# Ordering of the short-convolution buffers on VectorE in the even layer's input projection

A Trainium2 kernel in raw Bass, reviewed for correctness before it was run.

## The reference

~~~python
import jax, jax.numpy as jnp
from jax import lax
import numpy as np
D_MODEL = 2048
BATCH = 1
SEQ = 256
DEPTH = 2
DEC_BATCH = 8
DEC_SEQ = 1
PAST_LEN = 2048
PAGE_SIZE = 128
N_EVEN = (DEPTH + 1) // 2
N_ODD = DEPTH // 2
EPS = 1e-6
NEG_INF = -1e30
A_HEADS = 16
A_KV_HEADS = 4
A_GROUP = A_HEADS // A_KV_HEADS
HEAD_DIM = 64
A_WIDTH = A_HEADS * HEAD_DIM
A_KV_WIDTH = A_KV_HEADS * HEAD_DIM
WINDOW = 128
SWA_BLOCK = 128
ROPE_THETA = 10000.0
CONV_DIM = D_MODEL // 2
CONV_W = 3
GLA_HEADS = 4
GLA_WIDTH = D_MODEL // 2
GLA_DV = GLA_WIDTH // GLA_HEADS
GLA_DK = GLA_DV // 2
GLA_K_WIDTH = GLA_HEADS * GLA_DK
GLA_RANK = 16
GLA_TAU = 16.0
GLA_CHUNK = 64
POOL_DIM = D_MODEL // 2
POOL_WINDOWS = (2, 4, 8, 16)
POOL_GROUPS = 4
POOL_GDIM = POOL_DIM // POOL_GROUPS
POOL_BUF = 15
D_FF = -(-8 * D_MODEL // (3 * 256)) * 256
EVEN_IN = A_WIDTH + 2 * A_KV_WIDTH + 3 * CONV_DIM
EVEN_OUT = A_WIDTH + CONV_DIM
ODD_IN = 2 * GLA_K_WIDTH + 2 * GLA_WIDTH + GLA_RANK + POOL_DIM
ODD_OUT = GLA_WIDTH + POOL_DIM
kernel_name = 'hybrid_swa_conv_gla_pool_decode_step'
def rms_norm(x, g):
    x32 = x.astype(jnp.float32)
    y = x32 * lax.rsqrt(jnp.mean(x32 * x32, axis=-1, keepdims=True) + EPS)
    return (y * g.astype(jnp.float32)).astype(x.dtype)
def rope(x, pos):
    half = HEAD_DIM // 2
    inv = jnp.power(ROPE_THETA, -jnp.arange(half, dtype=jnp.float32) / half)
    ang = pos.astype(jnp.float32)[:, None] * inv[None, :]
    cos = jnp.cos(ang)[:, None, :]
    sin = jnp.sin(ang)[:, None, :]
    x32 = x.astype(jnp.float32)
    x1, x2 = x32[..., :half], x32[..., half:]
    return jnp.concatenate([x1 * cos - x2 * sin, x2 * cos + x1 * sin], axis=-1).astype(x.dtype)
def sink_attention(q, k, v, mask, sinks):
    s = jnp.einsum('...qhgd,...khd->...hgqk', q, k).astype(jnp.float32) * (HEAD_DIM ** -0.5)
    s = jnp.where(mask[..., None, None, :, :], s, NEG_INF)
    sink = sinks.astype(jnp.float32).reshape(A_KV_HEADS, A_GROUP, 1, 1)
    m = jnp.maximum(jnp.max(s, axis=-1, keepdims=True), sink)
    p = jnp.exp(s - m)
    p = p / (jnp.sum(p, axis=-1, keepdims=True) + jnp.exp(sink - m))
    return jnp.einsum('...hgqk,...khd->...qhgd', p.astype(v.dtype), v)
def swa_prompt(q, k, v, sinks):
    B, T = q.shape[:2]
    nb = T // SWA_BLOCK
    qb = q.reshape(B, nb, SWA_BLOCK, A_KV_HEADS, A_GROUP, HEAD_DIM)
    def band(a):
        ab = a.reshape(B, nb, SWA_BLOCK, A_KV_HEADS, HEAD_DIM)
        prev = jnp.concatenate([jnp.zeros_like(ab[:, :1]), ab[:, :-1]], axis=1)
        return jnp.concatenate([prev, ab], axis=2)
    kb, vb = band(k), band(v)
    qpos = jnp.arange(nb)[:, None] * SWA_BLOCK + jnp.arange(SWA_BLOCK)[None, :]
    kpos = (jnp.arange(nb)[:, None] - 1) * SWA_BLOCK + jnp.arange(2 * SWA_BLOCK)[None, :]
    diff = qpos[:, :, None] - kpos[:, None, :]
    mask = (diff >= 0) & (diff <= WINDOW) & (kpos[:, None, :] >= 0)
    o = sink_attention(qb, kb, vb, mask, sinks)
    return o.reshape(B, T, A_WIDTH)
def swa_sample(q, k_new, v_new, k_cache, v_cache, sinks):
    B, Ts = q.shape[:2]
    Lc = k_cache.shape[1]
    keys = jnp.concatenate([k_cache.astype(k_new.dtype), k_new], axis=1)
    vals = jnp.concatenate([v_cache.astype(v_new.dtype), v_new], axis=1)
    qpos = PAST_LEN + jnp.arange(Ts)
    kpos = jnp.concatenate([PAST_LEN - Lc + jnp.arange(Lc), qpos])
    diff = qpos[:, None] - kpos[None, :]
    mask = (diff >= 0) & (diff <= WINDOW)
    qg = q.reshape(B, Ts, A_KV_HEADS, A_GROUP, HEAD_DIM)
    o = sink_attention(qg, keys, vals, mask, sinks)
    return o.reshape(B, Ts, A_WIDTH), keys[:, -Lc:], vals[:, -Lc:]
def short_conv(u, prev, w):
    T = u.shape[1]
    ext = jnp.concatenate([prev.astype(u.dtype), u], axis=1)
    y = ext[:, 0:T] * w[0]
    for j in range(1, CONV_W):
        y = y + ext[:, j:j + T] * w[j]
    return y, ext[:, -(CONV_W - 1):]
def pool_mix(u, prev, n_prev, w_pool, scale):
    B, T, _ = u.shape
    ext_raw = jnp.concatenate([prev.astype(u.dtype), u], axis=1)
    ext = ext_raw.astype(jnp.float32)
    cs = jnp.concatenate([jnp.zeros((B, 1, POOL_DIM), jnp.float32), jnp.cumsum(ext, axis=1)], axis=1)
    t_idx = jnp.arange(T)
    outs = []
    for g, w in enumerate(POOL_WINDOWS):
        lo, hi = g * POOL_GDIM, (g + 1) * POOL_GDIM
        s = cs[:, POOL_BUF + 1:POOL_BUF + 1 + T, lo:hi] - cs[:, POOL_BUF + 1 - w:POOL_BUF + 1 - w + T, lo:hi]
        cnt = jnp.minimum(w, n_prev + t_idx + 1).astype(jnp.float32)
        outs.append(s / cnt[None, :, None] - ext[:, POOL_BUF:, lo:hi])
    d = jnp.stack(outs, axis=2).astype(u.dtype)
    y = jnp.einsum('btgc,gcd->btgd', d, w_pool).reshape(B, T, POOL_DIM) * scale
    return y, ext_raw[:, -POOL_BUF:]
def gla_chunked(q, k, v, gk, s0):
    B, T, H, DK = q.shape
    DV = v.shape[-1]
    C = GLA_CHUNK
    N = T // C
    q, k, gk = (a.reshape(B, N, C, H, DK) for a in (q, k, gk))
    v = v.reshape(B, N, C, H, DV)
    b = jnp.cumsum(gk, axis=2)
    b_last = b[:, :, -1:]
    qd = q * jnp.exp(b)
    kd = k * jnp.exp(-b)
    att = jnp.einsum('bnchd,bnjhd->bnhcj', qd, kd)
    att = jnp.where(jnp.tril(jnp.ones((C, C), dtype=bool)), att, 0.0)
    o_intra = jnp.einsum('bnhcj,bnjhe->bnche', att, v)
    delta = jnp.einsum('bnjhd,bnjhe->bnhde', k * jnp.exp(b_last - b), v)
    decay = jnp.exp(b_last[:, :, 0])
    def step(S, xs):
        dec, dl = xs
        return dec[..., None] * S + dl, S
    s_final, s_starts = lax.scan(step, s0, (decay.swapaxes(0, 1), delta.swapaxes(0, 1)))
    o_inter = jnp.einsum('bnchd,bnhde->bnche', qd, s_starts.swapaxes(0, 1))
    return (o_intra + o_inter).reshape(B, T, H, DV), s_final
def gla_recurrent(q, k, v, gk, s0):
    def step(S, xs):
        qt, kt, vt, gt = xs
        S = jnp.exp(gt)[..., None] * S + kt[..., :, None] * vt[..., None, :]
        return S, jnp.einsum('bhd,bhde->bhe', qt, S)
    s_final, o = lax.scan(step, s0, tuple(a.swapaxes(0, 1) for a in (q, k, v, gk)))
    return o.swapaxes(0, 1), s_final
def gla_mixer(zq, zk, zv, zg, zr, s0, w_alpha_up, b_alpha, out_gain, chunked):
    B, T, _ = zq.shape
    q = zq.reshape(B, T, GLA_HEADS, GLA_DK).astype(jnp.float32) * (GLA_DK ** -0.5)
    k = zk.reshape(B, T, GLA_HEADS, GLA_DK).astype(jnp.float32)
    v = zv.reshape(B, T, GLA_HEADS, GLA_DV).astype(jnp.float32)
    gk = jax.nn.log_sigmoid((zr @ w_alpha_up + b_alpha).astype(jnp.float32)) / GLA_TAU
    gk = gk.reshape(B, T, GLA_HEADS, GLA_DK)
    fn = gla_chunked if chunked else gla_recurrent
    o, s = fn(q, k, v, gk, s0.astype(jnp.float32))
    o = rms_norm(o, out_gain).reshape(B, T, GLA_WIDTH).astype(zv.dtype) * jax.nn.silu(zg)
    return o, s.astype(s0.dtype)
def mixer_even(h, pos, k_cache, v_cache, conv_prev, cache_len, w_in, w_out, q_gain, k_gain, sinks, conv_w, is_prompt):
    B, T, _ = h.shape
    z = h @ w_in
    zq, zk, zv, zb, zc, zh = jnp.split(z, [A_WIDTH, A_WIDTH + A_KV_WIDTH, A_WIDTH + 2 * A_KV_WIDTH,
                                          A_WIDTH + 2 * A_KV_WIDTH + CONV_DIM,
                                          A_WIDTH + 2 * A_KV_WIDTH + 2 * CONV_DIM], axis=-1)
    q = rope(rms_norm(zq.reshape(B, T, A_HEADS, HEAD_DIM), q_gain), pos)
    k = rope(rms_norm(zk.reshape(B, T, A_KV_HEADS, HEAD_DIM), k_gain), pos)
    v = zv.reshape(B, T, A_KV_HEADS, HEAD_DIM)
    if is_prompt:
        attn = swa_prompt(q, k, v, sinks)
        new_k, new_v = k[:, -cache_len:], v[:, -cache_len:]
    else:
        attn, new_k, new_v = swa_sample(q, k, v, k_cache, v_cache, sinks)
    conv_y, new_conv = short_conv(zc * zh, conv_prev, conv_w)
    y = jnp.concatenate([attn, zb * conv_y], axis=-1) @ w_out
    return y, new_k, new_v, new_conv
def mixer_odd(h, gla_s0, pool_prev, pool_prev_valid, w_in, w_out, w_alpha_up, b_alpha, gla_gain, w_pool, pool_scale, is_prompt):
    z = h @ w_in
    o1 = GLA_K_WIDTH
    o2 = o1 + GLA_K_WIDTH
    o3 = o2 + GLA_WIDTH
    o4 = o3 + GLA_WIDTH
    o5 = o4 + GLA_RANK
    zq, zk, zv, zg, zr, zp = jnp.split(z, [o1, o2, o3, o4, o5], axis=-1)
    oc, new_s = gla_mixer(zq, zk, zv, zg, zr, gla_s0, w_alpha_up, b_alpha, gla_gain, is_prompt)
    od, new_pool = pool_mix(zp, pool_prev, pool_prev_valid, w_pool, pool_scale)
    y = jnp.concatenate([oc, od], axis=-1) @ w_out
    return y, new_s, new_pool
def swiglu(x, wg, wu, wd):
    return (jax.nn.silu(x @ wg) * (x @ wu)) @ wd
def run_trunk(x, pos, k_cache, v_cache, conv_st, gla_st, pool_st, pool_prev_valid, cache_len, prm, is_prompt):
    nk_l, nv_l, nc_l, ng_l, np_l = [], [], [], [], []
    for layer in range(DEPTH):
        i = layer // 2
        h = rms_norm(x, prm['norm_mix'][layer])
        if layer % 2 == 0:
            kc = None if is_prompt else k_cache[i]
            vc = None if is_prompt else v_cache[i]
            y, nk, nv, nc = mixer_even(h, pos, kc, vc, conv_st[i], cache_len,
                                       prm['w_in_even'][i], prm['w_out_even'][i], prm['q_norm'][i],
                                       prm['k_norm'][i], prm['attn_sinks'][i], prm['conv_w'][i], is_prompt)
            nk_l.append(nk)
            nv_l.append(nv)
            nc_l.append(nc)
        else:
            y, ns, npool = mixer_odd(h, gla_st[i], pool_st[i], pool_prev_valid,
                                     prm['w_in_odd'][i], prm['w_out_odd'][i], prm['w_alpha_up'][i],
                                     prm['b_alpha'][i], prm['gla_out_norm'][i], prm['w_pool'][i],
                                     prm['pool_scale'][i], is_prompt)
            ng_l.append(ns)
            np_l.append(npool)
        x = x + y
        x = x + swiglu(rms_norm(x, prm['norm_ffn'][layer]), prm['w_gate'][layer], prm['w_up'][layer], prm['w_down'][layer])
    return x, jnp.stack(nk_l), jnp.stack(nv_l), jnp.stack(nc_l), jnp.stack(ng_l), jnp.stack(np_l)
def setup_inputs(seed: int = 0) -> dict:
    key = jax.random.key(seed)
    ks = jax.random.split(key, 26)
    f32 = jnp.float32
    def nrm(k, shape, scale):
        return jax.random.normal(k, shape, f32) * scale
    lc = min(WINDOW, PAST_LEN)
    return {
        'x_prompt': nrm(ks[0], (BATCH, SEQ, D_MODEL), 1.0),
        'x_sample': nrm(ks[1], (DEC_BATCH, DEC_SEQ, D_MODEL), 1.0),
        'cache_swa_k': nrm(ks[2], (N_EVEN, DEC_BATCH, lc, A_KV_HEADS, HEAD_DIM), 1.0),
        'cache_swa_v': nrm(ks[3], (N_EVEN, DEC_BATCH, lc, A_KV_HEADS, HEAD_DIM), 1.0),
        'state_conv': nrm(ks[4], (N_EVEN, DEC_BATCH, CONV_W - 1, CONV_DIM), 1.0),
        'state_gla': nrm(ks[5], (N_ODD, DEC_BATCH, GLA_HEADS, GLA_DK, GLA_DV), 2.0),
        'state_pool': nrm(ks[6], (N_ODD, DEC_BATCH, POOL_BUF, POOL_DIM), 1.0),
        'norm_mix': 1.0 + nrm(ks[7], (DEPTH, D_MODEL), 0.05),
        'norm_ffn': 1.0 + nrm(ks[8], (DEPTH, D_MODEL), 0.05),
        'w_in_even': nrm(ks[9], (N_EVEN, D_MODEL, EVEN_IN), D_MODEL ** -0.5),
        'w_out_even': nrm(ks[10], (N_EVEN, EVEN_OUT, D_MODEL), EVEN_OUT ** -0.5),
        'q_norm': 1.0 + nrm(ks[11], (N_EVEN, HEAD_DIM), 0.05),
        'k_norm': 1.0 + nrm(ks[12], (N_EVEN, HEAD_DIM), 0.05),
        'attn_sinks': nrm(ks[13], (N_EVEN, A_HEADS), 0.5),
        'conv_w': nrm(ks[14], (N_EVEN, CONV_W, CONV_DIM), CONV_W ** -0.5),
        'w_in_odd': nrm(ks[15], (N_ODD, D_MODEL, ODD_IN), D_MODEL ** -0.5),
        'w_out_odd': nrm(ks[16], (N_ODD, ODD_OUT, D_MODEL), ODD_OUT ** -0.5),
        'w_alpha_up': nrm(ks[17], (N_ODD, GLA_RANK, GLA_K_WIDTH), GLA_RANK ** -0.5),
        'b_alpha': nrm(ks[18], (N_ODD, GLA_K_WIDTH), 0.1),
        'gla_out_norm': 1.0 + nrm(ks[19], (N_ODD, GLA_DV), 0.05),
        'w_pool': nrm(ks[20], (N_ODD, POOL_GROUPS, POOL_GDIM, POOL_GDIM), POOL_GDIM ** -0.5),
        'pool_scale': 1.0 + nrm(ks[21], (N_ODD, POOL_DIM), 0.1),
        'w_gate': nrm(ks[22], (DEPTH, D_MODEL, D_FF), D_MODEL ** -0.5),
        'w_up': nrm(ks[23], (DEPTH, D_MODEL, D_FF), D_MODEL ** -0.5),
        'w_down': nrm(ks[24], (DEPTH, D_FF, D_MODEL), D_FF ** -0.5),
    }
def reference(x_prompt, x_sample, cache_swa_k, cache_swa_v, state_conv, state_gla, state_pool,
              norm_mix, norm_ffn, w_in_even, w_out_even, q_norm, k_norm, attn_sinks, conv_w,
              w_in_odd, w_out_odd, w_alpha_up, b_alpha, gla_out_norm, w_pool, pool_scale,
              w_gate, w_up, w_down):
    prm = {'norm_mix': norm_mix, 'norm_ffn': norm_ffn, 'w_in_even': w_in_even, 'w_out_even': w_out_even,
           'q_norm': q_norm, 'k_norm': k_norm, 'attn_sinks': attn_sinks, 'conv_w': conv_w,
           'w_in_odd': w_in_odd, 'w_out_odd': w_out_odd, 'w_alpha_up': w_alpha_up, 'b_alpha': b_alpha,
           'gla_out_norm': gla_out_norm, 'w_pool': w_pool, 'pool_scale': pool_scale,
           'w_gate': w_gate, 'w_up': w_up, 'w_down': w_down}
    cache_len = cache_swa_k.shape[2]
    B, T = x_prompt.shape[:2]
    dt = x_prompt.dtype
    zero_conv = jnp.zeros((N_EVEN, B, CONV_W - 1, CONV_DIM), dt)
    zero_gla = jnp.zeros((N_ODD, B, GLA_HEADS, GLA_DK, GLA_DV), dt)
    zero_pool = jnp.zeros((N_ODD, B, POOL_BUF, POOL_DIM), dt)
    y_prompt, pk, pv, pc, pg, pp = run_trunk(x_prompt, jnp.arange(T), None, None, zero_conv, zero_gla, zero_pool,
                                             0, cache_len, prm, True)
    y_sample, sk, sv, sc, sg, sp = run_trunk(x_sample, PAST_LEN + jnp.arange(x_sample.shape[1]),
                                             cache_swa_k, cache_swa_v, state_conv, state_gla, state_pool,
                                             min(POOL_BUF, PAST_LEN), cache_len, prm, False)
    return (y_prompt, y_sample, pk, pv, pc, pg, pp, sk, sv, sc, sg, sp)
_drawn_inputs = setup_inputs
def setup_inputs(seed=0):
    import zlib
    import numpy as np
    out = dict(_drawn_inputs(seed))
    spreads = {}
    factors = {'q_norm': 8.0, 'attn_sinks': 8.0, 'gla_out_norm': 3.978}
    for name, (base, spread) in spreads.items():
        noise = np.random.default_rng([zlib.crc32(name.encode()), seed]).standard_normal(out[name].shape)
        drawn = base * np.exp(spread * noise) if base else spread * noise
        out[name] = __import__('jax').numpy.asarray(drawn.astype(out[name].dtype))
    for name, factor in factors.items():
        out[name] = (out[name] * factor).astype(out[name].dtype)
    return out
~~~

## The kernel before

This version failed with a data race:

~~~text
RaceCondition: Single-core race (core 0)
WRITE(gbuf_58) without proper synchronization with prior op READ(gbuf_58) which is DVE instruction #220, but this WRITE is only synchronized with DVE instructions through #218.
Prior Instruction I-15720 : DVE TensorTensor wait:S[conv_h]>=1 out=[dt.float32r@hl_56_set+2112:[[11616, 128], [1, 1056]]] in=[dt.float32@gbuf_58_set:[[1056, 128], [1, 1056]], dt.float32@hh_55_set+2112:[[11616, 128], [1, 1056]]] op=AluOpType.subtract  update:S[conv_l]++1
Current Instruction I-15726 : DVE TensorTensor wait:S[tile_done]>=19 out=[dt.float32@gbuf_58_set:[[1056, 128], [1, 264]]] in=[dt.float32@ps_set:[[4096, 128], [1, 264]], dt.float32@rstd_60_set:[[264, 128], [1, 264]]] op=AluOpType.mult  update:S[evac_t]++1
~~~

Parts that the change does not touch are left out, as marked.

~~~python
from contextlib import ExitStack
import numpy as np
import concourse.bass as bass
from concourse import mybir
F32 = mybir.dt.float32
F32R = mybir.dt.float32r
BF16 = mybir.dt.bfloat16
I32 = mybir.dt.int32
ALU = mybir.AluOpType
ACT = mybir.ActivationFunctionType
AX = mybir.AxisListType.X
P = 128
D = 2048
TP, NB = 256, 8
T = TP + NB
KC = D // P
FF = 5632
FC = FF // P
HD, NH, NKV, GRP = 64, 16, 4, 4
PAST = 2048
EPS = 1e-6
GH, GDK, GDV = 4, 128, 256
CH = 64
NCH = TP // CH
WIN = (2, 4, 8, 16)
PB = 15
COLS = 512
RING = 4
AHEAD = 3
IN_UNITS = KC // 2
EVEN_GROUPS = 9
ATT = 32
U_EVEN = 0
U_OUT_E = U_EVEN + EVEN_GROUPS * IN_UNITS
U_FFN0 = U_OUT_E + 4 * IN_UNITS
GU_ITERS = FF // COLS
DN_UNITS = FC // 2
U_DN0 = U_FFN0 + GU_ITERS * 2 * IN_UNITS
U_ODD = U_DN0 + 4 * DN_UNITS
U_OUT_O = U_ODD + 8 * IN_UNITS + 2
U_FFN1 = U_OUT_O + 4 * IN_UNITS
U_DN1 = U_FFN1 + GU_ITERS * 2 * IN_UNITS
U_END = U_DN1 + 4 * DN_UNITS
G_EVEN = 0
G_OUT_E = G_EVEN + EVEN_GROUPS
G_FFN0 = G_OUT_E + 4
G_DN0 = G_FFN0 + 2 * GU_ITERS
G_ODD = G_DN0 + 4
G_OUT_O = G_ODD + 9
G_FFN1 = G_OUT_O + 4
G_DN1 = G_FFN1 + 2 * GU_ITERS
V_MIX, V_FFN, V_CONV, V_PSC, V_BAL, V_GLA, V_Q, V_K = 0, 32, 64, 88, 96, 100, 102, 103
NVEC = 104
C_ID, C_BLK, C_ROT, C_COS, C_SIN, C_MASK, C_TRI, C_CNT = 0, 128, 256, 384, 648, 912, 1168, 1232
C_ROW = C_CNT + 4 * 16
C_ALL = C_ROW + NB
K3 = 72
OUT_E_ORDER = (4, 5, 6, 0, 1, 2, 3, 7)
ATTN_UNITS = (3, 4, 5, 6)
OUT_O_ORDER = (4, 5, 6, 7, 0, 1, 2, 3)
ZR = 3072
ODD_COLS = (0, None, 512, 1024, 1536, 3088, 3600, 2048, 2560)
ODD_FIRST = (0, 8, 10, 18, 26, 34, 42, 50, 58)
# ... lines 64 to 92 left out
def decoder_step(nc, a, o):
# ... lines 94 to 97 left out
    with ctx:
        def sem(name):
            return ctx.enter_context(nc.semaphore(name))
# ... lines 101 to 188 left out
        ps = ctx.enter_context(nc.psum_tensor("ps", [P, 8, 512], F32))
# ... lines 190 to 251 left out
        conv_h = sem("conv_h")
        conv_l = sem("conv_l")
        gk_ps = sem("gk_ps")
        zb_ok = sem("zb_ok")
# ... lines 256 to 423 left out
        def _(pe):
# ... lines 425 to 583 left out
            def out_proj(U, G, order, tiles, even):
                with pe.Fori(0, 2, 1) as i:
                    for h in range(2):
                        for j in range(IN_UNITS):
# ... lines 588 to 591 left out
                            if even and h == 0 and j in (0, 2):
                                pe.wait_ge(conv_l, 1 + j // 2)
                            if even and h == 0 and j == 3:
                                pe.wait_ge(o_done, 5)
# ... lines 596 to 745 left out
            for q, (col, s0) in enumerate(zip(ODD_COLS, ODD_FIRST)):
                G = G_ODD + q
# ... lines 748 to 1040 left out
                        to = oF[:, 2 * h:2 * h + 2, 0:TP].rearrange("p e (q r c) -> p e q r c", q=2, r=2)
                        for r, bank in ((0, 4), (1, 7)):
                            ins = act.activation(to[:, :, :, r, :], ps[:, bank, 0:TP].rearrange("p (e q c) -> p e q c", e=2, q=2), ACT.Copy)
                        ins.then_inc(go_ok, 1)
                        act.wait_ge(st_ok, h + 1)
                        act.dma_start(o_gp[0, 0, h], st[:, h % 2, 3, :]).then_inc(d_go[h % 2], 16)
                if s == 40:
                    act.wait_ge(d_go[0], 32)
                    act.wait_ge(d_go[1], 32)
                    act.wait_ge(go_ps, 4)
                    act.dma_start(wpool[:, :, :], a["w_pool"][0].rearrange("g (k p) n -> p (g k) n", p=P)).then_inc(d_wp, 16)
                if s >= 38 and s % 2 == 0 and (s - 38) // 2 < NB:
                    key_rows((s - 38) // 2)
                if 0 <= s - 41 < 16:
                    q = s - 41
                    act.wait_ge(sg_ok, q + 1)
                    act.dma_start(gla_o[:, q // 2, 2 * (q % 2):2 * (q % 2) + 2, :], sgl[:, q % 4, :, :]).then_inc(d_gso[q % 4], 16)
                if 0 <= s - 42 < 12:
                    dec_load(s - 42 + 4)
                for half in range(2):
                    if s == 42 + 8 * half:
                        pool_rows(half)
                    if 44 + 8 * half <= s < 48 + 8 * half:
                        c = 4 * half + s - 44 - 8 * half
                        act.wait_ge(pm_ps, c + 1)
                        act.activation(yh[:, 8 + c, :], ps[:, 4, 0:T], ACT.Copy,
                                       scale=vec[:, V_PSC + c:V_PSC + c + 1]).then_inc(pmh, 1)
                if s == 56:
                    act.wait_ge(so_ps, 16)
                    own(act.activation(oF[:, :, TP:T], ps[:, 7, 0:64].rearrange("p (c b) -> p c b", c=8), ACT.Copy))
                if s == 57:
                    act.wait_ge(kd_ok, 1)
                    act.activation(sq4, oF[:, 0:4, :], ACT.Square)
                    act.activation(acc4, oF[:, 4:8, :], ACT.Square).then_inc(osq, 1)
                if s in (57, 65):
                    act.wait_ge(evac_g, G_ODD + 8 + (s - 57) // 8)
                    act.activation(gbuf[:, :, :], gbuf[:, :, :], ACT.Silu).then_inc(sg_silu, 1)
                for half in range(2):
                    if s == (62, 65)[half]:
                        act.wait_ge(oc_ok, half + 1)
                        act.activation(yh[:, 4 * half:4 * half + 4, :], oF[:, 4 * half:4 * half + 4, :], ACT.Copy).then_inc(och, 1)
                if s == 58:
                    act.wait_ge(oss, 1)
                    inverse_root(vf[:, :, :], ubuf[:, :, :], ps[:, 4:8, 0:T], GDV).then_inc(ostd, 1)
            out_proj(U_OUT_O, G_OUT_O, 3, V_FFN + KC, False)
            act.wait_ge(d_go[0], 32)
            act.wait_ge(d_go[1], 32)
            act.wait_ge(d_gso[0], 64)
            act.wait_ge(d_gso[1], 64)
            act.wait_ge(d_gso[2], 64)
            act.wait_ge(d_gso[3], 64)
            ffn(1, U_FFN1, G_FFN1, 3)
            act.wait_ge(d_out, 16 * 4)
            act.wait_ge(d_ct, 32)
            act.wait_ge(d_go[0], 32)
            act.wait_ge(d_go[1], 32)
            act.wait_ge(d_pt[0], 32)
            act.wait_ge(d_pt[1], 32)
            act.wait_ge(d_y[0], 32)
            act.wait_ge(d_y[1], 16)
            act.wait_ge(d_gso[0], 64)
            act.wait_ge(d_gso[1], 64)
            act.wait_ge(d_gso[2], 64)
            act.wait_ge(d_gso[3], 64)
        @block.vector
        def _(dve):
            steps = [0]
            def own(ins):
                steps[0] += 1
                ins.then_inc(dv, 1)
                dve.wait_ge(dv, steps[0])
            def head_lo(p):
                dve.wait_ge(xh_done, p + 1)
                for c in (2 * p, 2 * p + 1):
                    ins = dve.scalar_tensor_tensor(xl[c], x[:, c, :], vec[:, V_MIX + c:V_MIX + c + 1], xh[c].bitcast(F32),
                                                   ALU.mult, ALU.subtract)
                ins.then_inc(xl_done, 1)
            def norm_rest(r, c0, base):
                dve.wait_ge(xh_done, r + 5)
                for c in range(c0, c0 + 4):
                    ins = dve.scalar_tensor_tensor(xl[c], x[:, c, :], vec[:, base + c:base + c + 1], xh[c].bitcast(F32),
                                                   ALU.mult, ALU.subtract)
                ins.then_inc(xl_done, 1)
            def sum_squares(m):
                dve.wait_ge(acc_done, 3 * m + 3)
                own(dve.tensor_tensor(acc4[:, 0:2, :], acc4[:, 0:2, :], acc4[:, 2:4, :], ALU.add))
                dve.tensor_tensor(acc4[:, 0, :], acc4[:, 0, :], acc4[:, 1, :], ALU.add).then_inc(acc_sum, 1)
            def add_head():
                dve.wait_ge(sq_done, 4)
                dve.tensor_tensor(gbuf[:, :, :], gbuf[:, :, :], ubuf[:, :, :], ALU.add).then_inc(acc_done, 1)
                dve.wait_ge(acc_done, 2)
                dve.tensor_tensor(acc4, acc4, gbuf[:, :, :], ALU.add).then_inc(acc_done, 1)
                sum_squares(0)
            def add_squares(m, g):
                dve.wait_ge(sq_done, 4 * m + g + 1)
                if g > 1:
                    dve.wait_ge(acc_done, 3 * m + g - 1)
                dve.tensor_tensor(acc4, acc4, sq4, ALU.add).then_inc(acc_done, 1)
                if g == 3:
                    sum_squares(m)
            def refine(r, v, scratch, out):
                own(dve.tensor_tensor(scratch, r, r, ALU.mult))
                own(dve.scalar_tensor_tensor(scratch, scratch, -0.5, v, ALU.mult, ALU.mult))
                return dve.scalar_tensor_tensor(out, scratch, 1.5, r, ALU.add, ALU.mult)
            def norm_factor(m):
                dve.wait_ge(std_done, m + 1)
                refine(seed[:, :], acc4[:, 0, :], acc4[:, 1, :], rstd[:, :]).then_inc(rstd_done, 1)
                dve.wait_ge(rstd_done, m + 1)
            def take(G, dst, scale, tiles=4, done=None, bank=0):
                for t in range(tiles):
                    if t == 3:
                        dve.wait_ge(units_done, done)
                    else:
                        dve.wait_ge(tile_done, take.tiles + t + 1)
                    ins = dve.tensor_tensor(dst(t), ps[:, bank + t, 0:T], scale, ALU.mult)
                    ins.then_inc(evac_g if t == tiles - 1 else evac_t, 1)
                if tiles == 4:
                    take.tiles += 3
            take.tiles = 0
            for p in range(AHEAD):
                head_lo(p)
                split_lo(dve, p)
            def pair(i):
                q, p = divmod(i, 2)
                return q, p, P * (q + 1)
            def row_max(i, h):
                q, p, nk = pair(i)
                kv = 2 * p + h
                b = 24 * h
                mask = cst[:, C_MASK + 2 * P - nk:C_MASK + 2 * P].unsqueeze(1).broadcast_to([P, GRP, nk])
                dve.wait_ge(sc_done, i + 1)
                if i:
                    dve.wait_ge(pt_done, 2 * i - 1 + h)
                own(dve.tensor_tensor(prob[:, h, :, 0:nk],
                                      psf[:, (4 + 2 * h) * 512:(4 + 2 * h) * 512 + 4 * nk].rearrange("p (g k) -> p g k", g=4),
                                      mask, ALU.add))
                own(dve.reduce_max(small[:, b:b + 4], prob[:, h, :, 0:nk], AX))
                own(dve.scalar_tensor_tensor(small[:, b + 4:b + 8], small[:, b:b + 4], -HD ** -0.5,
                                             nsink_row[:, 4 * kv:4 * kv + 4], ALU.mult, ALU.min))
                dve.tensor_tensor(small[:, b + 8:b + 12], small[:, b + 4:b + 8], sink_row[:, 4 * kv:4 * kv + 4],
                                  ALU.add).then_inc(negm_done, 1)
            def normalise(i, h):
                nk = pair(i)[2]
                b = 24 * h
                dve.wait_ge(exp_done, 2 * i + h + 1)
                own(dve.tensor_tensor(small[:, b + 12:b + 16], small[:, b + 12:b + 16], small[:, b + 16:b + 20], ALU.add))
                own(dve.reciprocal(small[:, b + 20:b + 24], small[:, b + 12:b + 16]))
                dve.tensor_tensor(prob[:, h, :, 0:nk], prob[:, h, :, 0:nk],
                                  small[:, b + 20:b + 24].unsqueeze(2).broadcast_to([P, GRP, nk]), ALU.mult).then_inc(pn_done, 1)
            def out_lo(i):
                q, p, nk = pair(i)
                dve.wait_ge(oh_done, i + 1)
                at = (slice(0, P), slice(4 * p, 4 * p + 4), slice(q * P, (q + 1) * P))
                dve.tensor_tensor(yl[at], ps[:, 4, :].rearrange("p (g t) -> p g t", g=4), yh[at].bitcast(F32),
                                  ALU.subtract).then_inc(o_done, 1)
            def conv(h, j):
                for t in range(4):
                    w = vec[:, V_CONV + 8 * j + 4 * h + t:V_CONV + 8 * j + 4 * h + t + 1]
                    for dst, src in ((gbuf[:, t, 0:TP], conv_in[:, t, j:j + TP]),
                                     (gbuf[:, t, TP:T], conv_in[:, t, 258 + NB * j:266 + NB * j])):
                        if j == 0:
                            ins = dve.tensor_scalar(dst, src, w, None, ALU.mult)
                        else:
                            ins = dve.scalar_tensor_tensor(dst, src, w, dst, ALU.mult, ALU.add)
                own(ins)
            def conv_times(h):
                dve.wait_ge(evac_g, G_EVEN + 6 + 3 * h)
                dve.tensor_tensor(gbuf[:, :, :], ubuf[:, :, :], gbuf[:, :, :], ALU.mult).then_inc(conv_y, 1)
            for u in range(EVEN_GROUPS * IN_UNITS):
                done = U_EVEN + u + 1
                g, j = divmod(u, IN_UNITS)
                if j < IN_UNITS - 1:
                    split_lo(dve, U_EVEN + u + AHEAD)
                if u == 0:
                    dve.wait_ge(small_ok, 1)
                if u < IN_UNITS - AHEAD:
                    head_lo(u + AHEAD)
                if u == 4:
                    add_squares(0, 1)
                if u == 6:
                    add_head()
                if u == 8:
                    norm_factor(0)
                    take(G_EVEN, lambda t: qk[:, t, :], rstd[:, :], done=U_EVEN + IN_UNITS)
                if u == 16:
                    dve.wait_ge(d_sink, 16 * 5)
                    dve.wait_ge(d_vec, 16)
                    dve.wait_ge(d_cst, 16)
                    dve.tensor_scalar(nsink_row[:, :], sink_row[:, :], -1.0, None, ALU.mult)
                    dve.tensor_scalar(nsink_col[:, :], sink_col[:, :], -1.0, None, ALU.mult)
                    dve.tensor_tensor(dg[:, :], ident[:, 0:HD], ident[:, HD:P], ALU.add)
                    own(dve.memset(conv_in[:, :, 0:2], 0.0))
                    own(dve.memset(qd[:, :, :, :, :], 0.0))
                if j == IN_UNITS - 1:
                    if 0 < g < 3:
                        take(G_EVEN + g, lambda t: qk[:, 4 * g + t, :] if 4 * g + t < 10 else vF[:, t - 2, :], rstd[:, :], done=done,
                             bank=4 if g == 1 else 0)
                    elif g:
                        h, part = divmod(g - 3, 3)
                        if part == 0:
                            take(G_EVEN + g, lambda t: gbuf[:, t, :], rstd[:, :], done=done)
                        elif part == 1:
                            take(G_EVEN + g, lambda t: ubuf[:, t, :], rstd[:, :], done=done)
                            dve.wait_ge(evac_g, G_EVEN + g + 1)
                            dve.wait_ge(d_even, 16 * 2)
                            if h:
                                dve.wait_ge(d_ct, 16)
                            dve.tensor_tensor(conv_in[:, :, 2:258], ubuf[:, :, 0:TP], gbuf[:, :, 0:TP], ALU.mult)
                            dve.tensor_tensor(conv_in[:, :, 274:282], ubuf[:, :, TP:T], gbuf[:, :, TP:T], ALU.mult)
                            dve.tensor_copy(conv_in[:, :, 258:274], conv_st[:, 4 * h:4 * h + 4, :]).then_inc(conv_u, 1)
                            dve.wait_ge(conv_u, h + 1)
                        else:
                            take(G_EVEN + g, lambda t: ubuf[:, t, :], rstd[:, :], done=done)
                if j == IN_UNITS - 1:
                    split_lo(dve, U_EVEN + u + AHEAD)
                for h in range(2):
                    if u == 71 and h:
                        conv_times(1)
                    if u == (53, 71)[h]:
                        dve.wait_ge(conv_h, h + 1)
                        dve.tensor_tensor(yl[:, 8 + 4 * h:12 + 4 * h, :], gbuf[:, :, :],
                                          yh[:, 8 + 4 * h:12 + 4 * h, :].bitcast(F32), ALU.subtract).then_inc(conv_l, 1)
                for q, (c0, n) in enumerate(((0, 4), (4, 4), (8, 2))):
                    cs = slice(c0, c0 + n)
                    gain = vec[:, V_Q:V_Q + 1] if q < 2 else vec[:, V_K:V_K + 1]
                    if u == (11, 18, 26)[q]:
                        dve.wait_ge(qstd, q + 1)
                        own(refine(ubuf[:, 0:n, :], sq4[:, 0:n, :], gbuf[:, 0:n, :], ubuf[:, 0:n, :]))
                        dve.scalar_tensor_tensor(qk[:, cs, :], qk[:, cs, :], gain, ubuf[:, 0:n, :], ALU.mult, ALU.mult).then_inc(qnorm, 1)
                    if u == IN_UNITS * q + 13:
                        cos = cst[:, C_COS:C_COS + T].unsqueeze(1).broadcast_to([P, n, T])
                        sin = cst[:, C_SIN:C_SIN + T].unsqueeze(1).broadcast_to([P, n, T])
                        dve.wait_ge(qrot, q + 1)
                        dve.tensor_tensor(gbuf[:, 0:n, :], ps[:, qbank(q):qbank(q) + n, 0:T], sin, ALU.mult).then_inc(rot_read, 1)
                        own(dve.tensor_tensor(qk[:, cs, :], qk[:, cs, :], cos, ALU.mult))
                        dve.tensor_tensor(qk[:, cs, :], qk[:, cs, :], gbuf[:, 0:n, :], ALU.add).then_inc(qk_ready, 1)
                        dve.wait_ge(qk_ready, q + 1)
                i, at = divmod(u - ATT, 8)
                if 0 <= i < 4 and at in (0, 1):
                    row_max(i, at)
                if 0 <= i < 4 and at in (2, 3):
                    normalise(i, at - 2)
                if 0 <= i < 4 and at == 6:
                    out_lo(i)
                if u == 62:
                    for r in range(2):
                        rows = slice(HD * r, HD * (r + 1))
                        ins = dve.tensor_copy(qd[rows, :, :, r, :],
                                              qk[rows, 0:8, TP:T].rearrange("p (q c) b -> p q b c", q=2))
                    ins.then_inc(qd_ok, 1)
                if u == 63:
                    for p in range(2):
                        k = qk[:, 8 + p, TP:T].unsqueeze(1).broadcast_to([P, 4, NB])
                        ins = dve.tensor_tensor(prod[:, 32 * p:32 * p + 32].rearrange("p (c b) -> p c b", c=4),
                                                qk[:, 4 * p:4 * p + 4, TP:T], k, ALU.mult)
                    ins.then_inc(prod_ok, 1)
                if u == 65:
                    dve.wait_ge(sR_done, 1)
                    own(dve.reduce_max(small[:, 48:49], ps[:, 5, 0:P + 1], AX))
                    own(dve.scalar_tensor_tensor(small[:, 49:50], small[:, 48:49], -HD ** -0.5, nsink_col[:, :], ALU.mult, ALU.min))
                    dve.tensor_tensor(small[:, 50:51], small[:, 49:50], sink_col[:, :], ALU.add).then_inc(nS_done, 1)
                if u == 66:
                    dve.wait_ge(eS_done, 1)
                    own(dve.tensor_tensor(small[:, 51:52], small[:, 51:52], small[:, 52:53], ALU.add))
                    own(dve.reciprocal(small[:, 53:54], small[:, 51:52]))
                    own(dve.tensor_scalar(pS[:, 0:P + 1], pS[:, 0:P + 1], small[:, 53:54], None, ALU.mult))
                    dve.tensor_scalar(dg[:, :], dg[:, :], pS[:, P:P + 1], None, ALU.mult).then_inc(pS_ok, 1)
                for h, steps_at in enumerate(((44, 45, 50), (64, 65, 66))):
                    if u in steps_at:
                        conv(h, steps_at.index(u))
                if u == 51:
                    conv_times(0)
                if u == 68:
                    dve.wait_ge(pvS, 1)
                    dve.wait_ge(pTS_ok, 1)
                    for p in range(2):
                        v = vF[:, p, TP:T].unsqueeze(1).broadcast_to([P, 4, NB])
                        ins = dve.tensor_tensor(prod[:, 32 * p:32 * p + 32].rearrange("p (c b) -> p c b", c=4),
                                                pTS[:, P + 32 * p:P + 32 * p + 32].rearrange("p (c b) -> p c b", c=4), v, ALU.mult)
                    own(ins)
                    for r in range(2):
                        rows = slice(HD * r, HD * (r + 1))
                        mine = ps[rows, 7, 0:P].rearrange("p (q b r c) -> p q r c b", q=2, b=NB, r=2)[:, :, r, :, :]
                        sums = prod[rows, :].rearrange("p (q c b) -> p q c b", q=2, c=4)
                        ins = dve.tensor_tensor(sums, mine, sums, ALU.add)
                    ins.then_inc(oS_ok, 1)
                if u == 69:
                    dve.wait_ge(oh_done, 5)
                    dve.wait_ge(oS_ok, 1)
                    dve.tensor_tensor(yl[:, 0:8, TP:T], prod[:, :].rearrange("p (c b) -> p c b", c=8),
                                      yh[:, 0:8, TP:T].bitcast(F32), ALU.subtract).then_inc(o_done, 1)
            def residual(done, q):
                h = q % 2
                dve.wait_ge(units_done, done)
                dve.tensor_tensor(x[:, 4 * q:4 * q + 4, :], ps[:, 4 * h:4 * h + 4, 0:T], x[:, 4 * q:4 * q + 4, :],
                                  ALU.add).then_inc(evac_g, 1)
            def down(U, units, m, base):
                for q in range(4):
                    for j in range(units):
                        split_lo(dve, U + units * q + j + AHEAD)
                        if q > 1 and j == 2:
                            add_squares(m, q - 1)
                    residual(U + units * (q + 1), q)
                    norm_rest(4 * m + q, 4 * q, base)
            def out_proj(U, m, base):
                down(U, IN_UNITS, m, base)
            def ffn(layer, U, G, m):
                scale = rstd[:, :].unsqueeze(1).broadcast_to([P, 4, T])
                it = 11 * layer
                def gate_up(i, peeled):
                    for k in range(2 * IN_UNITS):
                        split_lo(dve, U + k + AHEAD, i=i, step=2 * IN_UNITS)
                        if peeled and k == 2:
                            add_squares(m, 3)
                        if peeled and k == 5:
                            norm_factor(m)
                        if k == IN_UNITS - 1:
                            dve.wait_ge(units_done, at_turn(dve, i, 2 * IN_UNITS, U + IN_UNITS))
                            dve.tensor_tensor(gbuf[:, :, :], ps[:, 0:4, 0:T], scale, ALU.mult).then_inc(evac_g, 1)
                    dve.wait_ge(units_done, at_turn(dve, i, 2 * IN_UNITS, U + 2 * IN_UNITS))
                    dve.tensor_tensor(ubuf[:, :, :], ps[:, 4:8, 0:T], scale, ALU.mult).then_inc(evac_g, 1)
                    evac_g_then = at_turn(dve, i, 2, G + 2)
                    silu_done_then = at_turn(dve, i, 1, it + 1)
                    dve.wait_ge(evac_g, evac_g_then)
                    dve.wait_ge(silu_done, silu_done_then)
                    dve.tensor_tensor(ubuf[:, :, :], ubuf[:, :, :], gbuf[:, :, :], ALU.mult).then_inc(h_ready, 1)
                    at = slice(0, 4) if i is None else bass.ds(dve.snap(i * 4), 4)
                    dve.wait_ge(hh_done, at_turn(dve, i, 1, it + 1))
                    dve.tensor_tensor(hl[:, at, :], ubuf[:, :, :], hh[:, at, :].bitcast(F32), ALU.subtract).then_inc(hid_done, 1)
                gate_up(None, True)
                with dve.Fori(1, GU_ITERS, 1) as i:
                    gate_up(i, False)
                U2, G2 = U + 2 * IN_UNITS * GU_ITERS, G + 2 * GU_ITERS
                if layer == 0:
                    down(U2, DN_UNITS, 2, V_MIX + KC)
                    return
                for q in range(4):
                    for j in range(DN_UNITS):
                        split_lo(dve, U2 + DN_UNITS * q + j + AHEAD)
                    h = q % 2
                    stage = (gbuf, ubuf)[h]
                    if q > 1:
                        dve.wait_ge(d_y[h], 16)
                    if q < 3:
                        dve.wait_ge(units_done, U2 + DN_UNITS * (q + 1))
                        dve.tensor_tensor(stage[:, :, :], ps[:, 4 * h:4 * h + 4, 0:T], x[:, 4 * q:4 * q + 4, :],
                                          ALU.add).then_inc(evac_g, 1)
                        continue
                    for t in range(4):
                        if t < 3:
                            dve.wait_ge(tile_done, take.tiles + t + 1)
                        else:
                            dve.wait_ge(units_done, U_END)
                        dve.tensor_tensor(stage[:, t, :], ps[:, 4 + t, 0:T], x[:, 12 + t, :], ALU.add).then_inc(evac_y, 1)
            out_proj(U_OUT_E, 1, V_FFN)
            ffn(0, U_FFN0, G_FFN0, 1)
            take.tiles = 3 * EVEN_GROUPS
            group_end = {s0 + (IN_UNITS if c is not None else 2) - 1: q for q, (c, s0) in enumerate(zip(ODD_COLS, ODD_FIRST))}
            def gla_states(h):
                dve.wait_ge(dl_ps, h + 1)
                if h >= 2:
                    dve.wait_ge(go_ps, h - 1)
                    dve.wait_ge(d_go[h % 2], 16)
                own(dve.tensor_copy(st[:, h % 2, 0, :], ps[:, 5, 0:GDV]))
                for n in range(1, NCH):
                    ins = dve.scalar_tensor_tensor(st[:, h % 2, n, :], st[:, h % 2, n - 1, :],
                                                   acc4[:, h, CH * n + CH - 1:CH * n + CH],
                                                   ps[:, 5 + n % 2, (n // 2) * GDV:(n // 2 + 1) * GDV], ALU.mult, ALU.add)
                    if n < NCH - 1:
                        own(ins)
                ins.then_inc(st_ok, 1)
            def dec_state(q):
                b, hp = divmod(q, 2)
                dve.wait_ge(kv_o, q + 1)
                dve.wait_ge(d_gs[q % 4], 16 * (q // 4 + 1))
                for k in range(2):
                    h = 2 * hp + k
                    ins = dve.scalar_tensor_tensor(sgl[:, q % 4, k, :], sgl[:, q % 4, k, :], acc4[:, h, TP + b:TP + b + 1],
                                                   ps[:, 5 + q % 2, k * GDV:(k + 1) * GDV], ALU.mult, ALU.add)
                ins.then_inc(sg_ok, 1)
            def window_means(g):
                w, cp = WIN[g], 2 * (g % 2)
                lvl = (w.bit_length() - 2) % 2
                u = ext[:, cp:cp + 2, PB:PB + TP]
                sm = tree[:, lvl, :, 16 - w:16 - w + TP]
                new = pst[:, 2 * g:2 * g + 2, PB::16]
                cnt = cst[:, C_CNT + 16 * g:C_CNT + 16 * g + 16].unsqueeze(1).broadcast_to([P, 2, 16])
                dve.wait_ge(tree_ok, g + 1)
                if g:
                    dve.wait_ge(pm_ps, 2 * g)
                dve.scalar_tensor_tensor(dmix[:, :, 16:TP], sm[:, :, 16:TP], 1.0 / w, u[:, :, 16:TP], ALU.mult, ALU.subtract)
                dve.tensor_tensor(dmix[:, :, 0:16], sm[:, :, 0:16], cnt, ALU.mult)
                own(dve.reduce_sum(small[:, 0:16].rearrange("p (c b) -> p c b", c=2),
                                   pst[:, 2 * g:2 * g + 2, :].rearrange("p c (b j) -> p c b j", b=NB)[:, :, :, 16 - w:16], AX))
                dve.tensor_tensor(dmix[:, :, 0:16], dmix[:, :, 0:16], u[:, :, 0:16], ALU.subtract)
                dve.scalar_tensor_tensor(dmix[:, :, TP:T], small[:, 0:16].rearrange("p (c b) -> p c b", c=2), 1.0 / w, new,
                                         ALU.mult, ALU.subtract).then_inc(dmix_ok, 1)
            for s in range(U_OUT_O - U_ODD):
                done = U_ODD + s + 1
                q = group_end.get(s)
                if q is None:
# ... lines 1442 to 1596 left out
_INS = ["x_prompt", "x_sample", "cache_swa_k", "cache_swa_v", "state_conv", "state_gla", "state_pool",
# ... lines 1598 to 1600 left out
_SENT = ["cache_swa_k", "cache_swa_v", "state_gla", "w_in_even", "w_out_even", "attn_sinks", "w_in_odd", "w_out_odd",
         "w_alpha_up", "w_pool", "w_gate", "w_up", "w_down"]
_OUTS = [(P, KC, T), (P, 2, 2, T - P), (NB, P - 1, NKV, HD), (NB, P - 1, NKV, HD), (P, 8, 26), (1, 1, GH, GDK, GDV),
# ... lines 1604 to 1609 left out
def kernel(**inputs):
# ... lines 1611 to 1621 left out
    a = {n: nc.dram_tensor(f"in_{n}", v.shape, F32, kind="ExternalInput").ap() for n, v in arrays.items()}
    o = [nc.dram_tensor(f"out_{i}", s, F32, kind="ExternalOutput").ap() for i, s in enumerate(_OUTS)]
# ... lines 1624 to 1635 left out
~~~

## The change

In the even layer, `gbuf` holds the short-convolution result of the first half until its high and low parts are stored in `yh` and `yl`. The second half's projection is then evacuated into the same buffer. The change makes VectorE wait on `conv_l` before that evacuation, so the low-part subtract has finished reading `gbuf`. Only the second half waits, since the first half has no earlier convolution result to protect.

~~~diff
--- before.py
+++ after.py
@@ -1237,8 +1237,10 @@
                              bank=4 if g == 1 else 0)
                     elif g:
                         h, part = divmod(g - 3, 3)
                         if part == 0:
+                            if h:
+                                dve.wait_ge(conv_l, 1)
                             take(G_EVEN + g, lambda t: gbuf[:, t, :], rstd[:, :], done=done)
                         elif part == 1:
                             take(G_EVEN + g, lambda t: ubuf[:, t, :], rstd[:, :], done=done)
                             dve.wait_ge(evac_g, G_EVEN + g + 1)
~~~

## The check

The check is the build for the chip, then a run in the instruction-level simulator with its race detector on. The run must end, and the outputs must be finite and agree with the reference within bounds. The ways it can end:

A. it passes
B. a data race: two accesses to the same memory (SBUF, PSUM or DRAM) that nothing orders, a PSUM bank conflict among them
C. a semaphore race: a wait that different increments can meet, or an increment or clear that is not ordered with a wait and can change what the wait sees
D. deadlock or hang: instructions wait on each other for ever, whether the build finds the cycle, the simulator stops, or the run times out
E. NaN or inf turns up in an output or on the way
F. wrong values: finite, but they differ from the reference by more than the check allows
G. a read of memory that was never written or still holds another tile's data, or an access out of bounds
H. the build refuses the kernel: no space, an operand or instruction that the hardware rules do not allow, or a check of the builder such as low-precision accumulation
I. the chip stops the program with an error

## The review, before the run

**The reported conflict.** The read is the subtract at `if u == (53, 71)[h]:`, which ends in `.then_inc(conv_l, 1)`. The write is the first tile of `take(G_EVEN + g, lambda t: gbuf[:, t, :], ...)` with g = 6, at u = 55. That tile waits on `tile_done` >= 19, which is 6 groups × 3 + 1.

The PE's unit 55 depends on a weight split issued AHEAD = 3 steps earlier, at u = 52. The tile wait therefore orders VectorE only up to that point, which fits "through #218", with the u = 53 subtract as #220.

The new `dve.wait_ge(conv_l, 1)` is met by that subtract alone. `conv_l` has two increments, at u = 53 and u = 71, both on VectorE. All four tiles of the take follow the wait in program order.

**Can the new wait hang?** `if h:` restricts it to g = 6. The subtract is issued two steps earlier on the same queue and needs only `conv_h` >= 1. The failed run had already passed that point. No cycle is added.

**Other readers of `gbuf`.** ScalarE's copy into `yh` is covered by `dve.wait_ge(conv_h, h + 1)` before the subtract. `conv_times(0)` at u = 51 precedes the subtract, so the new wait covers it too.

**Next uses of `gbuf`.**
- At u = 63 the `conv_in` products read it after `dve.wait_ge(evac_g, G_EVEN + g + 1)`, which is 8 and covers groups 6 and 7.
- `conv(1, 0)` at u = 64 overwrites it after `dve.wait_ge(conv_u, h + 1)`. The increment sits on the copy that follows both products.
- `conv` at 64, 65 and 66 ends each pass with `own(ins)`.
- `conv_times(1)` at u = 71 waits for `evac_g` >= 9, which the take just before it supplies.
- The u = 71 subtract reads `gbuf`, and the next write is in `gate_up`. That write waits for `units_done`, and the PE waited for `conv_l` >= 2 at j = 2 of the output projection.

**`ubuf`.** The take at u = 63 follows the read at u = 51, which is now ordered. The take at u = 71 follows the u = 63 reads, closed by `conv_u`. In the FFN, each turn's `ubuf` write follows PE units whose splits came after the previous `hl` subtract.

**`conv_in`.** The second-half write waits for `d_ct` >= 16. The first half's taps ended in `own` at u = 50.

**Output projection.** `OUT_E_ORDER` starts with units 4, 5, 6. Units 4 and 5 hold chunks 8–11 and need `conv_l` 1. Unit 6, at j = 2, needs `conv_l` 2. Unit 0, at j = 3, needs `o_done` 5, made of four `out_lo` calls plus the one at u = 69. The counts agree.

**PSUM.** The added wait only delays an evacuation of banks 0–3. The PE still reuses them through `evac_t` and `evac_g`, whose counts are unchanged. No operand shape or dtype changes.

**Decode attention after u = 55.** `prod` is rewritten at u = 68 only after `pvS` and `pTS_ok`. The in-place addition follows `own(ins)`, and u = 69 waits for `oS_ok` and `oh_done` 5. `small[:, 48:54]` is disjoint from the row statistics in columns 0–47.

**Odd layer, visible part.** `gla_states` waits for `go_ps` and `d_go` before reusing `st`. `window_means` waits for `pm_ps` >= 2g before reusing `dmix` and `small`. Group ends at s = 57 and 65 match ScalarE's `evac_g` waits.

**Least trusted.** The failed run stopped at u = 55, so it says nothing about later code. ScalarE's copy for the second convolution half and most of the odd-layer VectorE code are not shown. A further VectorE conflict inside the three-step lag would look just like this one. None appears in the shown code, where each close reuse has `own` or an explicit semaphore.

**Numerics.** The arithmetic and rounding are unchanged, so values depend on the existing scheme.

Chances: A 71%, B 14%, C 2%, D 4%, E 1%, F 5%, G 1%, H 1%, I 1%.

Forecast: A

## The result

The version passed the check. It also gave the right result on a Trainium2 chip.

## Why

The message from the earlier run can be placed by counting. `take` adds 3 to `take.tiles` for each four-tile group. Groups 0 to 5 give 18, so the write waiting on `S[tile_done]>=19` is the first tile of group 6, taken at u = 6 × 8 + 7 = 55. There `divmod(g - 3, 3)` gives h = 1, part = 0.

The prior read has the offset `+2112` = 8 × 264 and increments `conv_l`. It is the subtract at `if u == (53, 71)[h]:` with h = 0, at u = 53.

**What was missing.** The unit that ends group 6 is unit 55. Its `split_lo` is issued at u = 52, because the loop splits `U_EVEN + u + AHEAD` and `AHEAD` is 3. A wait on that unit's tile therefore proves VectorE progress only to a point before u = 53, which agrees with "only synchronized with DVE instructions through #218".

Between the subtract and the take, VectorE runs the split for unit 57 and `out_lo(2)` (the split for unit 56 stands at the top of u = 53, before the subtract), and none of the code shown there waits on VectorE's own progress. The `own` calls of `normalise(2, 1)` come at u = 51, too early to help.

**What orders it now.** `dve.wait_ge(conv_l, 1)` stands before all four tiles of the take. The only increment that can meet it is the u = 53 subtract, because the other one is at u = 71, later on the same queue. The two versions differ in these lines alone, and the race was gone in the run after the change.

**Why the wait cannot hang.** Its holder, at u = 53, comes before the waiter, at u = 55, on the same queue. The subtract needs only `conv_h` at 1, and the failed run reached the later write, so that need was met. Two slips would have hung by construction (not run):
- Without `if h:`, the wait would also stand at u = 31, ahead of the u = 53 subtract that it needs. VectorE would wait for itself.
- With a threshold of 2, the waiter at u = 55 would need the subtract at u = 71, again further down its own queue.

A wait on `conv_h` instead would not name the right event. That semaphore is waited on before the subtract, so it says nothing about the subtract's own read.

**Why the first half needs nothing.** The take at u = 31 overwrites a `gbuf` last read in the visible code by the rotary add at u = 29. That add increments `qk_ready`, and `dve.wait_ge(qk_ready, q + 1)` follows at once.

**Neighbouring reuses.**
- The `ubuf` take at u = 63 follows the u = 51 product. Unit 63 is split at u = 60, so the tile wait already covers it.
- `conv(1, 0)` at u = 64 overwrites `gbuf` after `dve.wait_ge(conv_u, h + 1)`.
- The u = 71 product waits for `evac_g` at 9, which the take of group 8 supplies.
- The PE waits for `conv_l` at 1 and at 2 at j = 0 and j = 2 of the output projection. Both are thresholds that a new reader of the semaphore does not disturb.

The values stay as they were: no operand, dtype or arithmetic changes, and the passing run agreed with the reference.

**Not settled.** No run shows that the earlier version gave wrong numbers on the chip. ScalarE's write of the high part, `split_lo` and much of the odd layer are left out above. For those the passing check and the run on the chip are the only evidence.

## On a chip

The simulator's pass leaves open the hardware's own timing and its own activation arithmetic; the run on a Trainium2 chip gave the right result for this version. Whether the unordered reuse of the earlier version would have done damage on a chip is not shown: the Trainium skill's VectorE page reports stale same-engine reads after a write without a semaphore, but gives no measurement for a write that follows another instruction's read.

## The review in hindsight

The review forecast the pass and was right. The deciding steps were the count "`tile_done` >= 19, which is 6 groups × 3 + 1", which placed the write at u = 55, and "The new `dve.wait_ge(conv_l, 1)` is met by that subtract alone", which showed both that the order is complete and that nothing later is needed to release it.

It also tested the reason for the old gap, the three-step lag of the splits, against the other reuses of `gbuf` and `ubuf`, instead of stopping at the reported pair.

One step was left short. It explained the gap by the lag but did not check that nothing between u = 53 and u = 55 waits on VectorE itself. The `own` calls at u = 51 and their absence from `out_lo(2)` at u = 54 would have filled this in for the code shown; the message's "through #218" already says that nothing later was ordered. The phrase "which is now ordered" for the u = 51 read of `ubuf` also credits the change with an order that the split of unit 63 at u = 60 already gave.

## What to carry to other kernels

When an engine overwrites a buffer that it read a few instructions earlier, do not count a wait on another engine as proof that the read is over: work out how far back in the queue that other engine's progress reaches, prefetch distance included. Close the gap with the semaphore that the reading instruction itself increments. Then check with numbers that the increment comes earlier on the queue than the wait on every trip, and that no other increment can meet the threshold first, as `if h:` and the threshold 1 ensure here.
